# A change to a kernel

A Trainium2 kernel in Tile. Each change is traced through the code before it is run; then its result is given, and at the end why.

## The inputs

From the reference program:

~~~python
D_MODEL = 1024
BATCH = 1
SEQ = 1024
DEPTH = 1
N_GROUPS = 4
GROUP_W = D_MODEL // N_GROUPS
MIX_W = N_GROUPS * GROUP_W
HEADS = 4
HEAD_DIM = GROUP_W // HEADS
Q_BLOCK = 128
EPS = 1e-6
NSA_KV_DIM = HEAD_DIM
CMP_LEN = 32
CMP_STRIDE = 16
CMP_HIDDEN = 256
SLC_BLOCK = 64
SLC_TOPK = 16
WINDOW = 512
N_NSA_BRANCH = 3
DIFF_QK_DIM = HEAD_DIM // 2
DIFF_V_DIM = HEAD_DIM
RET_CHUNK = 128
SSM_HEAD_DIM = HEAD_DIM
SSM_HEADS = GROUP_W // SSM_HEAD_DIM
SSM_GROUPS = 2
SSM_STATE = 128
CONV_W = 4
CONV_CH = GROUP_W + 2 * SSM_GROUPS * SSM_STATE
SSM_CHUNK = 128
N_ALIBI_HEADS = 2 * HEADS
IN_W = sum(w for _, w in IN_LAYOUT)
kernel_name = "hymba_nsa_diff_retnet_ssd_trunk"
_first_inputs = setup_inputs
_narrow_inputs = setup_inputs
~~~

The reference program's inputs, by name, type and shape:

~~~text
x: float32 [1, 1024, 1024]
norm_w: float32 [1, 1024]
w_in: float32 [1, 1024, 3984]
w_out: float32 [1, 1024, 1024]
nsa_pe_k: float32 [1, 32, 64]
nsa_pe_v: float32 [1, 32, 64]
nsa_w_ck1: float32 [1, 2048, 256]
nsa_w_ck2: float32 [1, 256, 64]
nsa_w_cv1: float32 [1, 2048, 256]
nsa_w_cv2: float32 [1, 256, 64]
diff_lam_q1: float32 [1, 32]
diff_lam_k1: float32 [1, 32]
diff_lam_q2: float32 [1, 32]
diff_lam_k2: float32 [1, 32]
diff_subln_w: float32 [1, 64]
ret_gn_w: float32 [1, 256]
ssm_conv_w: float32 [1, 4, 768]
ssm_conv_b: float32 [1, 768]
ssm_dt_bias: float32 [1, 4]
ssm_A_log: float32 [1, 4]
ssm_D: float32 [1, 4]
ssm_norm_w: float32 [1, 256]
final_norm_w: float32 [1024]
~~~

## The kernel

This version passes the check below.

~~~python
import math
from contextlib import ExitStack
import numpy as np
import concourse.bass as bass
import concourse.tile as tile
from concourse import mybir
from concourse._compat import with_exitstack
F32 = mybir.dt.float32
F32R = mybir.dt.float32r
BF16 = mybir.dt.bfloat16
AF = mybir.ActivationFunctionType
ALU = mybir.AluOpType
AX = mybir.AxisListType.X
PSUM = bass.MemoryType.PSUM
S = 1024
D = 1024
P = 128
NT = S // P
NK = D // P
EPS = 1e-6
LAM_INIT = 0.8 - 0.6 * math.exp(-0.3 * 0)
NEG = -3.0e38
WINDOW = 512
PRIO = 3000
NSA_SLOPES = [2.0 ** (-(2 * i + 1)) for i in range(4)]
DIFF_SLOPES = [2.0 ** (-(2 * i + 2)) for i in range(4)]
OFF = {}
_o = 0
for _n, _w in (("nsa_q", 256), ("k_cmp", 64), ("v_cmp", 64), ("k_slc", 64), ("v_slc", 64),
               ("k_win", 64), ("v_win", 64), ("gate", 12), ("nsa_z", 256), ("diff_q", 256),
               ("diff_k", 256), ("diff_v", 256), ("diff_z", 256), ("ret_q", 256), ("ret_k", 256),
               ("ret_v", 256), ("ret_z", 256), ("ssm_z", 256), ("xbc", 768), ("dt", 4)):
    OFF[_n] = _o
    _o += _w
def shape_constants():
    f = np.float32
    p = np.arange(P)
    t = np.arange(S)
    causal = np.where(p[None, :] > p[:, None], NEG, 0.0)
    lower = np.where(p[None, :] > p[:, None], 0.0, NEG)
    causal_t = np.where(p[:, None] > p[None, :], NEG, 0.0)
    n = np.arange(64)
    cmpm = np.where((16 * n[None, None, :] + 31 <= (np.arange(NT)[None, :, None] * P + p[:, None, None]))
                    & (n < 63)[None, None, :], 0.0, NEG)
    masks = np.concatenate([causal, lower, causal_t, cmpm.reshape(P, -1)], axis=1)
    tri = np.concatenate([np.eye(P), (p[:, None] <= p[None, :]), (p[:, None] > p[None, :])], axis=1)
    lg = np.log(1.0 - 2.0 ** (-5.0 - np.arange(4)))
    rel = p[None, :] - p[:, None]
    dec = np.where(rel[:, None, :] >= 0, np.exp(lg[None, :, None] * np.maximum(rel, 0)[:, None, :]), 0.0) / 8.0
    head_of = np.stack([(2 * j + (p >= 64)) for j in range(2)], axis=1)
    xi = np.exp(lg[head_of][:, :, None] * (p[None, None, :] + 1.0)) / 8.0
    zeta = np.exp(lg[None, :] * (P - 1.0 - p[:, None]))
    cd = np.exp(lg[head_of] * P)
    ret = np.concatenate([dec.reshape(P, -1), xi.reshape(P, -1), zeta, cd], axis=1)
    kaug = np.zeros((64, S))
    kaug[0] = t
    kaug[1] = 1.0
    kaugc = np.zeros((64, 64))
    kaugc[0, :63] = 16 * n[:63] + 15.5
    kaugc[1] = 1.0
    qaug = np.zeros((8, 64, S))
    for i, s in enumerate(NSA_SLOPES + DIFF_SLOPES):
        qaug[i, 0] = s
        qaug[i, 1] = -s * t
    return {"c_masks": masks.astype(f), "c_tri": tri.astype(f), "c_ret": ret.astype(f),
            "c_kaug": kaug.astype(f), "c_kaugc": kaugc.astype(f), "c_qaug": qaug.astype(f)}
def merge(*streams):
    live = [[g, float(n), 0] for g, n in streams]
    while live:
        s = min(live, key=lambda e: e[2] / e[1])
        try:
            next(s[0])
            s[2] += 1
        except StopIteration:
            live.remove(s)
def run(g):
    for _ in g:
        pass
def chain(*gens):
    for g in gens:
        yield from g
@with_exitstack
def hybrid_trunk_kernel(ctx: ExitStack, tc: tile.TileContext, a, out, dbg=None):
    nc = tc.nc
    V, A, T, G, SP = nc.vector, nc.scalar, nc.tensor, nc.gpsimd, nc.sync
    pool = ctx.enter_context(tc.tile_pool(name="sb", bufs=1))
    psum = ctx.enter_context(tc.tile_pool(name="ps", bufs=1, space=PSUM))
    dram = ctx.enter_context(tc.tile_pool(name="dr", bufs=1, space=bass.MemoryType.DRAM))
    RINGS = dict(wraw=(1, 4352), whi=(2, 4352), wlo=(2, 4352), ev=(4, 2048), P=(6, 4096), pth=(2, 2048),
                 ptl=(2, 2048), t=(6, 1024), sm=(32, 64), cin=(2, 2080), ch=(3, 1536))
    SLOTS = dict(h=16, b=13)
    rings = {n: pool.ring(b * sz, name="r_" + n) for n, (b, sz) in RINGS.items()}
    slots = {n: [pool.ring(4096, name=f"s_{n}{i}") for i in range(c)]
             for n, c in SLOTS.items()}
    held = {}
    uid = [0]
    def sb(tag, shape, dt=F32):
        uid[0] += 1
        name = f"{tag}{uid[0]}"
        if tag in rings:
            return rings[tag].tile(shape, dt, name=name, padded_shape=[P] + list(shape[1:]))
        assert slots[tag], tag + " has no free slot"
        s = slots[tag].pop(0)
        t = s.tile(shape, dt, name=name)
        held[t.tensor.name] = (tag, s)
        return t
    def free(*tiles):
        for t in tiles:
            tag, s = held.pop(t.tensor.name)
            slots[tag].append(s)
    def const(name, shape, dt=F32):
        return pool.tile(shape, dt, name=name, tag=name, bufs=1)
    PSB = dict(S=3, PT=2, O=1, mm=1, R=1)
    def ps(tag, shape):
        uid[0] += 1
        return psum.tile(shape, F32, name=f"{tag}{uid[0]}", tag=tag, bufs=PSB[tag])
    def bc(ap, n):
        return ap[:, :, None].to_broadcast([ap.shape[0], ap.shape[1], n])
    tri = const("tri", [P, 3, P])
    SP.dma_start(tri, a["c_tri"].rearrange("p (a b) -> p a b", a=3))
    ident, tri_le, tri_gt = tri[:, 0, :], tri[:, 1, :], tri[:, 2, :]
    rows = sb("t", [P, P])
    NVEC = [("norm_w", 8), ("nsa_pe_k", 16), ("nsa_pe_v", 16), ("ssm_conv_w", 24), ("ssm_conv_b", 6),
            ("ssm_norm_w", 2), ("ret_gn_w", 2)]
    vofs, r = {}, 0
    for n, cnt in NVEC:
        vofs[n] = r
        src = a[n][0]
        if len(src.shape) == 1:
            src = src.rearrange("(r c) -> r c", c=P)
        elif src.shape[1] == 64:
            src = src.rearrange("(r two) c -> r (two c)", two=2)
        else:
            src = src.rearrange("w (r c) -> (w r) c", c=P)
        SP.dma_start(rows[r:r + cnt, :], src)
        r += cnt
    vofs["subln"] = r
    for s in range(2):
        SP.dma_start(rows[r:r + 1, 64 * s:64 * s + 64], a["diff_subln_w"])
    r += 1
    nvec = r
    x = a["x"][0]
    xt = []
    for t in range(NT):
        xx = sb("P", [P, D])
        SP.dma_start(xx, x[t * P:(t + 1) * P, :])
        xt.append(xx)
        if t == 3:
            break
    pv = ps("mm", [P, P])
    T.transpose(pv[:, :nvec], rows[:nvec, :], ident[:nvec, :nvec])
    vec = const("vec", [P, nvec])
    V.tensor_copy(vec, pv[:, :nvec])
    def vcol(name, i):
        return vec[:, vofs[name] + i:vofs[name] + i + 1]
    mhalf = const("mhalf", [P, 32])
    G.memset(mhalf, -0.5)
    def rsqrt_mean(dst, ssq, n):
        V.tensor_scalar(dst, ssq, 1.0 / n, EPS, op0=ALU.mult, op1=ALU.add)
        G.tensor_tensor(dst, dst, mhalf[:, :dst.shape[-1]], op=ALU.pow)
    h_hi = [sb("h", [P, S], F32R) for _ in range(NK)]
    h_lo = [sb("h", [P, S], F32R) for _ in range(NK)]
    for u in range(2):
        for t in range(4 * u, 4 * u + 4):
            if u:
                xx = sb("P", [P, D])
                SP.dma_start(xx, x[t * P:(t + 1) * P, :])
                xt.append(xx)
            sq = sb("b", [P, D])
            ss = sb("sm", [P, 2])
            A.activation(sq, xt[t], AF.Square, accum_out=ss[:, 0:1])
            free(sq)
            rsqrt_mean(ss[:, 1:2], ss[:, 0:1], D)
            V.tensor_scalar(xt[t], xt[t], ss[:, 1:2], None, op0=ALU.mult)
        for k in range(NK):
            pt = ps("PT", [P, 512])
            for q in range(4):
                T.transpose(pt[:, q * P:(q + 1) * P], xt[4 * u + q][:, k * P:(k + 1) * P], ident)
            hs = slice(u * 512, u * 512 + 512)
            A.activation(h_hi[k][:, hs], pt, AF.Copy, scale=vcol("norm_w", k))
            V.scalar_tensor_tensor(h_lo[k][:, hs], pt, vcol("norm_w", k), h_hi[k][:, hs].bitcast(F32),
                                   op0=ALU.mult, op1=ALU.subtract)
    mk = const("mk", [P, 3 * P + NT * 64], BF16)
    mkf = sb("b", [P, 3 * P + NT * 64])
    SP.dma_start(mkf, a["c_masks"])
    G.tensor_scalar(mk, mkf, 1.0, 0.0, op0=ALU.mult, op1=ALU.add)
    free(mkf)
    m_causal, m_lower, m_causal_t = mk[:, 0:P], mk[:, P:2 * P], mk[:, 2 * P:3 * P]
    m_cmp = mk[:, 3 * P:].rearrange("p (i n) -> p i n", n=64)
    ident_bf = const("ident_bf", [P, P], BF16)
    V.tensor_copy(ident_bf, ident)
    ones = const("ones", [P, P])
    G.memset(ones, 1.0)
    cret = const("cret", [P, 512 + 256 + 4 + 2])
    SP.dma_start(cret, a["c_ret"])
    c_dec, c_xi, c_zeta, c_cd = cret[:, 0:512], cret[:, 512:768], cret[:, 768:772], cret[:, 772:774]
    w_in = a["w_in"][0].rearrange("(k p) c -> p k c", p=P)
    w_out = a["w_out"][0].rearrange("(k p) c -> p k c", p=P)
    def weights(w, cols):
        c = sum(n for _, n in cols)
        step = 8 if c <= 128 else 4
        parts = []
        for k0 in range(0, NK, step):
            raw = sb("wraw", [P, step, c])
            o = 0
            for off, n in cols:
                SP.dma_start(raw[:, :, o:o + n], w[:, k0:k0 + step, off:off + n])
                o += n
            hi = sb("whi", [P, step, c], F32R)
            lo = sb("wlo", [P, step, c], F32R)
            A.activation(hi, raw, AF.Copy)
            G.tensor_tensor(lo, raw, hi.bitcast(F32), op=ALU.subtract)
            parts.append((hi, lo))
        return [(parts[k // step][0][:, k % step, :], parts[k // step][1][:, k % step, :]) for k in range(NK)]
    def proj_t(cols, evac):
        w = weights(w_in, cols)
        for u in range(2):
            hs = slice(u * 512, u * 512 + 512)
            p = ps("mm", [P, 512])
            for k in range(NK):
                T.matmul(p, w[k][0], h_hi[k][:, hs], start=(k == 0), stop=False)
                T.matmul(p, w[k][1], h_hi[k][:, hs], start=False, stop=False)
                T.matmul(p, w[k][0], h_lo[k][:, hs], start=False, stop=(k == NK - 1))
                if k == 3:
                    yield
            evac(u, p)
            yield
    def proj_n(cols, evac):
        c = sum(n for _, n in cols)
        w = weights(w_in, cols)
        for t in range(NT):
            hs = slice(t * P, (t + 1) * P)
            p = ps("mm", [P, c])
            for k in range(NK):
                T.matmul(p, h_hi[k][:, hs], w[k][0], start=(k == 0), stop=False)
                T.matmul(p, h_hi[k][:, hs], w[k][1], start=False, stop=False)
                T.matmul(p, h_lo[k][:, hs], w[k][0], start=False, stop=(k == NK - 1))
            evac(t, p)
            yield
    def split(hi, lo, src, scale=1.0):
        A.activation(hi, src, AF.Copy, scale=scale)
        if scale == 1.0:
            V.tensor_tensor(lo, src, hi.bitcast(F32), op=ALU.subtract)
        else:
            V.scalar_tensor_tensor(lo, src, scale, hi.bitcast(F32), op0=ALU.mult, op1=ALU.subtract)
    def move(dst, src):
        SP.dma_start(dst.bitcast(F32), src.bitcast(F32))
    gates = const("gates", [P, NT, 12])
    dtraw = const("dtraw", [P, NT, 4])
    d_vd = dram.tile([P, 4, NT, P], F32R, name="d_vd")
    def evac_n1(t, p):
        st = sb("ev", [P, 4, P], F32R)
        pv = p[:, 0:256].rearrange("p (h d) -> p h d", h=4)
        split(st[:, :, 0:64], st[:, :, 64:128], pv)
        move(d_vd[:, :, t, :], st)
        V.tensor_copy(gates[:, t, :], p[:, 256:268])
        V.tensor_copy(dtraw[:, t, :], p[:, 268:272])
    lamt = sb("t", [P, 4, 32])
    for i, n in enumerate(("diff_lam_q1", "diff_lam_k1", "diff_lam_q2", "diff_lam_k2")):
        SP.dma_start(lamt[:, i, :], a[n].to_broadcast([P, 32]))
    lam = const("lam", [P, 4])
    V.tensor_tensor(lamt[:, 0:3:2, :], lamt[:, 0:3:2, :], lamt[:, 1:4:2, :], op=ALU.mult)
    V.tensor_reduce(lam[:, 0:2], lamt[:, 0:3:2, :], axis=AX, op=ALU.add)
    A.activation(lam[:, 0:2], lam[:, 0:2], AF.Exp)
    V.tensor_tensor(lam[:, 2:3], lam[:, 1:2], lam[:, 0:1], op=ALU.subtract)
    V.tensor_scalar(lam[:, 2:3], lam[:, 2:3], -LAM_INIT, None, op0=ALU.add)
    neglam = lam[:, 2:3]
    d_kaug = dram.tile([64, S], F32R, name="d_kaug")
    d_qaug = dram.tile([8, 64, S], F32R, name="d_qaug")
    G.dma_start(d_kaug, a["c_kaug"])
    G.dma_start(d_qaug, a["c_qaug"])
    qa, ka, vd = {}, {}, {}
    def stack_store(name, n):
        return dram.tile([2, n, S], F32R, name=name)
    d_dq, d_dk, d_nq = (stack_store("d_" + n, 256) for n in ("dq", "dk", "nq"))
    d_nk = stack_store("d_nk", P)
    def evac_split(store, j, scale=1.0):
        def f(u, p):
            hi, lo = sb("ev", [P, 512], F32R), sb("ev", [P, 512], F32R)
            split(hi, lo, p, scale)
            for i, e in enumerate((hi, lo)):
                move(store[i, j * P:(j + 1) * P, u * 512:u * 512 + 512], e)
        return f
    def load_diff(h):
        vd[h] = sb("b", [P, NT, P], F32R)
        move(vd[h], d_vd[:, h])
        for m in range(2):
            rs = slice(64 * h + 32 * m, 64 * h + 32 * m + 32)
            q, k = sb("b", [P, S], F32R), sb("b", [P, S], F32R)
            qa[h, m], ka[h, m] = q, k
            for i, (a_, b_) in enumerate(((0, 0), (0, 1), (1, 0))):
                ds_ = slice(32 * i, 32 * i + 32)
                move(k[ds_, :], d_dk[b_, rs, :])
                move(q[ds_, :], d_dq[a_, rs, :])
            move(q[96:128, :], d_qaug[4 + h, 0:32, :])
            move(k[96:128, :], d_kaug[0:32, :])
    def score_chunks(c0, c1):
        while c0 < c1:
            e = min(c1, (c0 // 512 + 1) * 512)
            yield c0, e
            c0 = e
    def softmax_row(n, score, st, m, dst):
        banks = []
        for ci, (c0, c1) in enumerate(score_chunks(0, n)):
            s = ps("S", [P, 512])
            score(s[:, :c1 - c0], c0, c1)
            V.tensor_reduce(st[:, 8 + ci:9 + ci], s[:, :c1 - c0], axis=AX, op=ALU.max, negate=True)
            banks.append((s, c0, c1))
        nm = st[:, 8:9]
        if len(banks) == 2:
            nm = st[:, 10:11]
            V.tensor_tensor(nm, st[:, 8:9], st[:, 9:10], op=ALU.min)
        for ci, (s, c0, c1) in enumerate(banks):
            A.activation(dst[:, c0:c1], s[:, :c1 - c0], AF.Exp, bias=nm, scale=1.0,
                         accum_out=st[:, (11 + ci if len(banks) == 2 else 2 + m):(12 + ci if len(banks) == 2 else 3 + m)])
        if len(banks) == 2:
            V.tensor_tensor(st[:, 2 + m:3 + m], st[:, 11:12], st[:, 12:13], op=ALU.add)
    def transposed_pv(o, blocks, first, last):
        done = 0
        i = 0
        while i < len(blocks):
            grp, cols = [], 0
            while i < len(blocks) and cols + len(blocks[i][1]) * P <= 512:
                grp.append((blocks[i], cols))
                cols += len(blocks[i][1]) * P
                i += 1
            kk = grp[0][0][0].shape[0]
            pt = ps("PT", [P, 512])
            for (vv, pb), c in grp:
                for n, (_, blk) in enumerate(pb):
                    T.transpose(pt[:kk, c + n * P:c + n * P + P], blk, ident)
            hi, lo = sb("pth", [P, 512], F32R), sb("ptl", [P, 512], F32R)
            split(hi[:kk, :cols], lo[:kk, :cols], pt[:kk, :cols])
            for (vv, pb), c in grp:
                w = len(pb) * P
                oc = slice(pb[0][0], pb[0][0] + w)
                done += 1
                T.matmul(o[:, oc], vv, hi[:kk, c:c + w], start=(first and done == 1), stop=False)
                T.matmul(o[:, oc], vv, lo[:kk, c:c + w], start=False, stop=(last and done == len(blocks)))
            yield
    r0 = const("r0", [P, NT, 4])
    y_diff = {}
    def diff_head(h):
        j, h2 = divmod(h, 2)
        if h == 0:
            load_diff(0)
        if h2 == 0:
            y_diff[j] = sb("b", [P, S])
        for ip in range(4):
            if ip == 2 and h < 3:
                need("diff1" if h else "diff0")
                load_diff(h + 1)
            pair = (2 * ip, 2 * ip + 1)
            pa = []
            for i in pair:
                n = (i + 1) * P
                st, st2 = sb("sm", [P, 16]), sb("sm", [P, 16])
                pm = []
                for m in range(2):
                    def score(s, c0, c1):
                        T.matmul(s, qa[h, m][:, i * P:(i + 1) * P], ka[h, m][:, c0:c1], start=True, stop=(c1 < n))
                        if c1 == n:
                            T.matmul(s[:, i * P - c0:n - c0], ident_bf, m_causal, start=False, stop=True)
                    pp = sb("P", [P, S])
                    softmax_row(n, score, st if m == 0 else st2, m, pp)
                    pm.append(pp)
                V.tensor_copy(st[:, 3:4], st2[:, 3:4])
                V.tensor_scalar(st[:, 2:4], st[:, 2:4], 1e-30, None, op0=ALU.max)
                V.reciprocal(st[:, 4:6], st[:, 2:4])
                V.tensor_copy(r0[:, i, h:h + 1], st[:, 4:5])
                V.scalar_tensor_tensor(st[:, 6:7], st[:, 5:6], neglam, st[:, 2:3], op0=ALU.mult, op1=ALU.mult)
                V.scalar_tensor_tensor(pm[0][:, :n], pm[1][:, :n], st[:, 6:7], pm[0][:, :n],
                                       op0=ALU.mult, op1=ALU.add)
                pa.append(pm[0])
                yield
            o = ps("O", [P, 256])
            blocks = []
            for kb in range(pair[1] + 1):
                pb = [(n * P, pa[n][:, kb * P:(kb + 1) * P]) for n in range(2) if kb <= pair[n]]
                blocks.append((vd[h][:, kb, :], pb))
            yield from transposed_pv(o, blocks, True, True)
            tmp = sb("t", [P, 256])
            hs = slice(h2 * 64, h2 * 64 + 64)
            A.activation(tmp[hs, :], o[64:128, :], AF.Copy)
            V.tensor_tensor(y_diff[j][hs, ip * 256:(ip + 1) * 256], o[0:64, :], tmp[hs, :], op=ALU.add)
            yield
        free(qa[h, 0], qa[h, 1], ka[h, 0], ka[h, 1], vd[h])
    d_diff = dram.tile([S, 256], F32, name="d_diff")
    d_ret = dram.tile([S, 256], F32, name="d_ret")
    d_ssm = dram.tile([S, 256], F32, name="d_ssm")
    def diff_finish(j):
        hs = slice(2 * j, 2 * j + 2)
        for t in range(NT):
            p = ps("R", [P, P])
            T.transpose(p, y_diff[j][:, t * P:(t + 1) * P], ident)
            y, sq, st = sb("t", [P, 2, 64]), sb("t", [P, 2, 64]), sb("sm", [P, 8])
            V.tensor_tensor(y, p.rearrange("p (h d) -> p h d", h=2), bc(r0[:, t, hs], 64), op=ALU.mult)
            G.tensor_tensor(sq, y, y, op=ALU.mult)
            V.tensor_reduce(st[:, 0:2], sq, axis=AX, op=ALU.add)
            rsqrt_mean(st[:, 4:6], st[:, 0:2], 64)
            V.tensor_tensor(y, y, bc(st[:, 4:6], 64), op=ALU.mult)
            SP.dma_start(d_diff[t * P:(t + 1) * P, j * P:(j + 1) * P].rearrange("p (h d) -> p h d", h=2), y)
            yield
        free(y_diff[j])
    dtt = const("dtt", [P, 10, 32])
    ex = const("ex", [P, 3, 32])
    hst = const("hst", [P, 2, P])
    dskip = const("dskip", [P, 4])
    cwh = const("cwh", [P, 30])
    def ssd_prep():
        b = const("ssmb", [P, 8])
        SP.dma_start(b[:, 0:4], a["ssm_dt_bias"].to_broadcast([P, 4]))
        SP.dma_start(b[:, 4:8], a["ssm_A_log"].to_broadcast([P, 4]))
        SP.dma_start(dskip, a["ssm_D"].to_broadcast([P, 4]))
        V.tensor_scalar(cwh, vec[:, vofs["ssm_conv_w"]:vofs["ssm_conv_w"] + 30], 0.5, None, op0=ALU.mult)
        A.activation(b[:, 4:8], b[:, 4:8], AF.Exp)
        V.tensor_scalar(b[:, 4:8], b[:, 4:8], -1.0, None, op0=ALU.mult)
        u, w, e, r, s, s2, acc, dt, da, dd = [dtt[:, i, :] for i in range(10)]
        def hb(ap):
            return ap[:, None, :].to_broadcast([P, NT, 4])
        def v3(ap):
            return ap.rearrange("p (c h) -> p c h", h=4)
        V.tensor_tensor(v3(u), dtraw, hb(b[:, 0:4]), op=ALU.add)
        V.scalar_tensor_tensor(w, u, -1.0, u, op0=ALU.mult, op1=ALU.max)
        A.activation(e, w, AF.Exp, scale=-1.0)
        V.tensor_scalar(w, e, 2.0, None, op0=ALU.add)
        V.reciprocal(r, w)
        V.tensor_tensor(s, e, r, op=ALU.mult)
        V.tensor_tensor(s2, s, s, op=ALU.mult)
        V.tensor_scalar(acc, s2, 1.0 / 17, None, op0=ALU.mult)
        for d in (15, 13, 11, 9, 7, 5, 3):
            V.scalar_tensor_tensor(acc, acc, 1.0 / d, s2, op0=ALU.add, op1=ALU.mult)
        V.scalar_tensor_tensor(acc, acc, 1.0, s, op0=ALU.add, op1=ALU.mult)
        V.tensor_scalar(w, u, 0.0, None, op0=ALU.max)
        V.scalar_tensor_tensor(dt, acc, 2.0, w, op0=ALU.mult, op1=ALU.add)
        V.tensor_tensor(v3(da), v3(dt), hb(b[:, 4:8]), op=ALU.mult)
        p = ps("R", [P, 96])
        T.matmul(p[:, 0:32], tri_le, da, start=True, stop=True)
        T.matmul(p[:, 32:64], tri_gt, da, start=True, stop=True)
        T.matmul(p[:, 64:96], ones, da, start=True, stop=True)
        A.activation(ex, p.rearrange("p (a c) -> p a c", a=3), AF.Exp)
        V.tensor_tensor(dd, dt, ex[:, 1, :], op=ALU.mult)
        V.memset(hst, 0.0)
        yield
    d_conv = dram.tile([6, P, S], F32, name="d_conv")
    def evac_conv(i):
        st = {}
        def f(u, p):
            cin = sb("cin", [P, 516])
            if u == 0:
                V.memset(cin[:, 0:4], 0.0)
            else:
                V.tensor_copy(cin[:, 0:4], st["cin"][:, 512:516])
            st["cin"] = cin
            A.activation(cin[:, 4:516], p, AF.Copy)
            acc = sb("ev", [P, 512])
            A.activation(acc, cin[:, 4:516], AF.Identity, bias=cwh[:, 24 + i:25 + i], scale=cwh[:, 18 + i:19 + i])
            for w in range(3):
                V.scalar_tensor_tensor(acc, cin[:, 1 + w:513 + w], cwh[:, 6 * w + i:6 * w + i + 1],
                                       acc, op0=ALU.mult, op1=ALU.add)
            th = sb("ev", [P, 512])
            A.activation(th, acc, AF.Tanh)
            V.scalar_tensor_tensor(acc, th, 1.0, acc, op0=ALU.add, op1=ALU.mult)
            SP.dma_start(d_conv[i, :, u * 512:u * 512 + 512], acc)
        return f
    def ssd_group(g):
        dt, da, dd = dtt[:, 7, :], dtt[:, 8, :], dtt[:, 9, :]
        for c in range(NT):
            cs = slice(c * P, (c + 1) * P)
            hc = slice(c * 4 + 2 * g, c * 4 + 2 * g + 2)
            ch = sb("ch", [P, 3, P])
            SP.dma_start(ch, d_conv[g:6:2, :, cs].rearrange("a p c -> p a c"))
            xT, bT, cT = ch[:, 0, :], ch[:, 1, :], ch[:, 2, :]
            p1 = ps("R", [P, 384])
            T.transpose(p1[:, 0:128], xT, ident)
            T.transpose(p1[:, 128:256], bT, ident)
            T.matmul(p1[:, 256:384], bT, cT, start=True, stop=True)
            xb = sb("t", [P, 3, P])
            A.activation(xb, p1.rearrange("p (a c) -> p a c", a=3), AF.Copy)
            xn = xb[:, 0, :].rearrange("p (h d) -> p h d", h=2)
            xs = sb("t", [P, 2, 2, 64])
            V.tensor_tensor(xs[:, 0], xn, bc(dt[:, hc], 64), op=ALU.mult)
            G.tensor_tensor(xs[:, 1], xn, bc(dd[:, hc], 64), op=ALU.mult)
            tr = sb("t", [P, 2, P])
            for h in range(2):
                V.tensor_scalar(tr[:, h, :], tri_le, da[:, c * 4 + 2 * g + h:c * 4 + 2 * g + h + 1], None,
                                op0=ALU.mult)
            p2 = ps("R", [P, 2, P])
            T.matmul(p2, tri_gt, tr, start=True, stop=False)
            T.matmul(p2, ident_bf, m_causal_t[:, None, :].to_broadcast([P, 2, P]), start=False, stop=True)
            seg = sb("t", [P, 2, P])
            A.activation(seg, p2, AF.Exp)
            V.tensor_tensor(seg, xb[:, 2:3, :].to_broadcast([P, 2, P]), seg, op=ALU.mult)
            p3 = ps("R", [P, 384])
            T.matmul(p3[:, 128:256], cT, hst[:, g, :], start=True, stop=True)
            T.matmul(p3[:, 256:384], xb[:, 1, :], xs[:, 1], start=True, stop=True)
            for h in range(2):
                T.matmul(p3[:, h * 64:h * 64 + 64], seg[:, h, :], xs[:, 0, h, :], start=True, stop=True)
            hv = hst[:, g, :].rearrange("p (h d) -> p h d", h=2)
            V.tensor_tensor(hv, hv, bc(ex[:, 2, hc], 64), op=ALU.mult)
            V.tensor_tensor(hst[:, g, :], hst[:, g, :], p3[:, 256:384], op=ALU.add)
            y = sb("t", [P, 2, 2, 64])
            V.tensor_tensor(y[:, 0], p3[:, 128:256].rearrange("p (h d) -> p h d", h=2), bc(ex[:, 0, hc], 64),
                            op=ALU.mult)
            G.tensor_tensor(y[:, 1], xn, bc(dskip[:, 2 * g:2 * g + 2], 64), op=ALU.mult)
            G.tensor_tensor(y[:, 0], y[:, 0], y[:, 1], op=ALU.add)
            V.tensor_tensor(y[:, 0], p3[:, 0:128].rearrange("p (h d) -> p h d", h=2), y[:, 0], op=ALU.add)
            SP.dma_start(d_ssm[cs, g * P:(g + 1) * P].rearrange("p (h d) -> p h d", h=2), y[:, 0])
            yield
    d_rqk = dram.tile([2, 2, P, S], F32, name="d_rqk")
    d_rv = dram.tile([S, 256], F32, name="d_rv")
    def evac_rqk(i, j):
        def f(u, p):
            e = sb("ev", [P, 512])
            A.activation(e, p, AF.Copy)
            SP.dma_start(d_rqk[i, j, :, u * 512:u * 512 + 512], e)
        return f
    def evac_rv(t, p):
        e = sb("ev", [P, 256])
        A.activation(e, p, AF.Copy)
        SP.dma_start(d_rv[t * P:(t + 1) * P, :], e)
    sbd = const("sbd", [P, P])
    def ret_pair(j):
        V.memset(sbd, 0.0)
        for c in range(NT):
            cs = slice(c * P, (c + 1) * P)
            ch = sb("ch", [P, 3, P])
            SP.dma_start(ch[:, 0:2, :], d_rqk[:, j, :, cs].rearrange("a p c -> p a c"))
            SP.dma_start(ch[:, 2, :], d_rv[cs, j * P:(j + 1) * P])
            q, k, v = ch[:, 0, :], ch[:, 1, :], ch[:, 2, :]
            v3 = v.rearrange("p (h d) -> p h d", h=2)
            w = sb("t", [P, 2, P])
            p1 = ps("R", [P, 2, P])
            T.transpose(p1[:, 1, :], k, ident)
            for h in range(2):
                hs = slice(64 * h, 64 * h + 64)
                pw = p1[:, 0, :] if h == 0 else ps("PT", [P, P])
                T.matmul(pw, k[hs, :], q[hs, :], start=True, stop=True)
                V.tensor_tensor(w[:, h, :], pw, c_dec[:, 256 * j + P * h:256 * j + P * h + P], op=ALU.mult)
            kv = sb("t", [P, 2, P])
            A.activation(kv[:, 0, :], p1[:, 1, :], AF.Copy)
            G.tensor_tensor(kv[:, 1, :].rearrange("p (h d) -> p h d", h=2), v3, bc(c_zeta[:, 2 * j:2 * j + 2], 64),
                            op=ALU.mult)
            qx = sb("t", [P, P])
            G.tensor_tensor(qx, q, c_xi[:, j * P:(j + 1) * P], op=ALU.mult)
            p2 = ps("R", [P, 2, P])
            T.matmul(p2[:, 0, :], qx, sbd, start=True, stop=False)
            for h in range(2):
                T.matmul(p2[:, 0, 64 * h:64 * h + 64], w[:, h, :], v[:, 64 * h:64 * h + 64],
                         start=False, stop=(h == 1))
            T.matmul(p2[:, 1, :], kv[:, 0, :], kv[:, 1, :], start=True, stop=True)
            for h in range(2):
                hs = slice(64 * h, 64 * h + 64)
                V.scalar_tensor_tensor(sbd[hs, hs], sbd[hs, hs], c_cd[hs, j:j + 1], p2[hs, 1, hs],
                                       op0=ALU.mult, op1=ALU.add)
            o = sb("t", [P, 2, 2, 64])
            st = sb("sm", [P, 8])
            pv = p2[:, 0, :].rearrange("p (h d) -> p h d", h=2)
            V.tensor_reduce(st[:, 0:2], pv, axis=AX, op=ALU.add)
            V.tensor_scalar(st[:, 0:2], st[:, 0:2], 1.0 / 64, None, op0=ALU.mult)
            V.tensor_tensor(o[:, 0], pv, bc(st[:, 0:2], 64), op=ALU.subtract)
            G.tensor_tensor(o[:, 1], o[:, 0], o[:, 0], op=ALU.mult)
            V.tensor_reduce(st[:, 2:4], o[:, 1], axis=AX, op=ALU.add)
            rsqrt_mean(st[:, 4:6], st[:, 2:4], 64)
            V.tensor_tensor(o[:, 0], o[:, 0], bc(st[:, 4:6], 64), op=ALU.mult)
            SP.dma_start(d_ret[cs, j * P:(j + 1) * P].rearrange("p (h d) -> p h d", h=2), o[:, 0])
            yield
    q1, q2, k1, k2 = {}, {}, {}, {}
    vvs = {}
    d_vs = dram.tile([2, P, NT, P], F32R, name="d_vs")
    def load_nsa_k(n):
        bs = slice(64, 128) if n == "win" else slice(0, 64)
        k1[n], k2[n] = sb("b", [P, S], F32R), sb("b", [P, S], F32R)
        move(k1[n][0:64, :], d_nk[0, bs, :])
        move(k1[n][64:128, :], d_nk[1, bs, :])
        move(k2[n][0:64, :], d_nk[0, bs, :])
        move(k2[n][64:128, :], d_kaug)
    def evac_nsa_v(u, p):
        vt = sb("ev", [P, 512])
        A.activation(vt, p, AF.Copy)
        pt = ps("PT", [P, 4, P])
        for t in range(4):
            T.transpose(pt[:, t, :], vt[:, t * P:(t + 1) * P], ident)
        for b, n in enumerate(("slc", "win")):
            e = sb("ev", [P, 4, P], F32R)
            split(e[:, :, 0:64], e[:, :, 64:128], pt[:, :, b * 64:b * 64 + 64])
            move(d_vs[b, :, 4 * u:4 * u + 4, :], e)
    def load_nsa_v():
        for b, n in enumerate(("slc", "win")):
            vvs[n] = sb("b", [P, NT, P], F32R)
            move(vvs[n], d_vs[b])
    def load_nsa_q(h):
        q1[h], q2[h] = sb("b", [P, S], F32R), sb("b", [P, S], F32R)
        hs = slice(64 * h, 64 * h + 64)
        move(q1[h][0:64, :], d_nq[0, hs, :])
        move(q1[h][64:128, :], d_nq[0, hs, :])
        move(q2[h][0:64, :], d_nq[1, hs, :])
        move(q2[h][64:128, :], d_qaug[h])
    d_kv = dram.tile([P, S], F32, name="d_kv")
    def evac_cmp(u, p):
        ev = sb("ev", [P, 512])
        A.activation(ev, p, AF.Copy)
        SP.dma_start(d_kv[:, u * 512:u * 512 + 512], ev)
    k1c = const("k1c", [P, 64], F32R)
    k2c = const("k2c", [P, 64], F32R)
    vvc = const("vvc", [64, P], F32R)
    def compress():
        w2, hid = const("cw2", [P, 2, 64]), const("chid", [P, 2, 64])
        G.dma_start(k2c[64:128, :], a["c_kaugc"])
        for n in "kv":
            blk = sb("b", [P, 16, 64])
            ks = sb("b", [P, S])
            rows_ = slice(0, 64) if n == "k" else slice(64, 128)
            SP.dma_start(ks[0:64, :], d_kv[rows_, :])
            SP.dma_start(ks[64:128, 0:1023], d_kv[rows_, 1:1024])
            V.memset(blk[:, :, 63:64], 0.0)
            src = ks[:, 0:1008].rearrange("p (n l) -> p n l", l=16)
            pe = vofs["nsa_pe_" + n]
            w1 = a["nsa_w_c%s1" % n][0].rearrange("(j p) c -> p j c", p=P)
            SP.dma_start(w2, a["nsa_w_c%s2" % n][0].rearrange("(j p) c -> p j c", p=P))
            for jj in range(16):
                if jj < 8:
                    s = src[:, :, 2 * jj:2 * jj + 1]
                else:
                    s = ks[:, 16:1024].rearrange("p (n l) -> p n l", l=16)[:, :, 2 * jj - 16:2 * jj - 15]
                G.tensor_scalar(blk[:, jj, 0:63], s.rearrange("p n l -> p (n l)"),
                                vec[:, pe + jj:pe + jj + 1], 1.0, op0=ALU.add, op1=ALU.mult)
            free(ks)
            yield
            for half in range(2):
                p = ps("R", [P, 64])
                for q in range(2):
                    wt = sb("b", [P, 8, P])
                    SP.dma_start(wt, w1[:, 8 * q:8 * q + 8, half * P:(half + 1) * P])
                    for jj in range(8):
                        T.matmul(p, wt[:, jj, :], blk[:, 8 * q + jj, :], start=(q + jj == 0),
                                 stop=(q == 1 and jj == 7))
                    free(wt)
                th = sb("t", [P, 2, 64])
                A.activation(th[:, 0, :], p, AF.Tanh, scale=0.5)
                V.tensor_scalar(th[:, 0, :], th[:, 0, :], 0.5, 0.5, op0=ALU.mult, op1=ALU.add)
                V.tensor_tensor(hid[:, half, :], p, th[:, 0, :], op=ALU.mult)
                yield
            free(blk)
            p = ps("R", [P, 64])
            if n == "k":
                for half in range(2):
                    T.matmul(p[0:64, :], w2[:, half, :], hid[:, half, :], start=(half == 0), stop=(half == 1))
                split(k1c[0:64, :], k2c[0:64, :], p[0:64, :])
                move(k1c[64:128, :], k2c[0:64, :])
                A.activation(k2c[0:64, :], p[0:64, :], AF.Copy)
            else:
                for half in range(2):
                    T.matmul(p[0:64, :], hid[:, half, :], w2[:, half, :], start=(half == 0), stop=(half == 1))
                split(vvc[:, 0:64], vvc[:, 64:128], p[0:64, :])
            yield
    y_nsa = {}
    def gate_prep():
        A.activation(gates, gates, AF.Tanh, scale=0.5)
        V.tensor_scalar(gates, gates, 0.5, 0.5, op0=ALU.mult, op1=ALU.add)
        yield
    def nsa_pair(hp):
        y_nsa[hp] = sb("b", [P, S])
        for i in range(NT):
            qs = slice(i * P, (i + 1) * P)
            heads = (2 * hp, 2 * hp + 1)
            o = ps("O", [P, 256])
            st = sb("sm", [P, 8])
            s = ps("S", [P, 2, 64])
            T.matmul(s, ident_bf, m_cmp[:, i:i + 1, :].to_broadcast([P, 2, 64]), start=True, stop=False)
            for n, h in enumerate(heads):
                T.matmul(s[:, n, :], q1[h][:, qs], k1c, start=False, stop=False)
                T.matmul(s[:, n, :], q2[h][:, qs], k2c, start=False, stop=(n == 1))
            V.tensor_reduce(st[:, 0:2], s, axis=AX, op=ALU.max, negate=True)
            V.tensor_scalar(st[:, 0:2], st[:, 0:2], 1e30, None, op0=ALU.min)
            pc = sb("t", [P, 2, 64])
            for n in range(2):
                A.activation(pc[:, n, :], s[:, n, :], AF.Exp, bias=st[:, n:n + 1], scale=1.0,
                             accum_out=st[:, 2 + n:3 + n])
            V.tensor_scalar(st[:, 2:4], st[:, 2:4], 1e-30, None, op0=ALU.max)
            V.reciprocal(st[:, 4:6], st[:, 2:4])
            V.tensor_tensor(st[:, 4:6], st[:, 4:6], gates[:, i, 6 * hp:6 * hp + 6:3], op=ALU.mult)
            V.tensor_tensor(pc, pc, bc(st[:, 4:6], 64), op=ALU.mult)
            yield from transposed_pv(o, [(vvc, [(n * P, pc[:, n, :]) for n in range(2)])], True, False)
            for bi, b in enumerate(("win", "slc")):
                b0 = max(0, i - 4) if b == "win" else 0
                n = (i + 1 - b0) * P
                st, st2 = sb("sm", [P, 16]), sb("sm", [P, 16])
                pp = []
                for m, h in enumerate(heads):
                    def score(s, c0, c1):
                        kc = slice(b0 * P + c0, b0 * P + c1)
                        lower = b == "win" and i >= 4 and c0 == 0
                        diag = c1 == n
                        T.matmul(s, q1[h][:, qs], k1[b][:, kc], start=True, stop=False)
                        T.matmul(s, q2[h][:, qs], k2[b][:, kc], start=False, stop=not (lower or diag))
                        if lower:
                            T.matmul(s[:, 0:P], ident_bf, m_lower, start=False, stop=not diag)
                        if diag:
                            T.matmul(s[:, n - P - c0:n - c0], ident_bf, m_causal, start=False, stop=True)
                    pt = sb("P", [P, S])
                    softmax_row(n, score, st if m == 0 else st2, m, pt)
                    pp.append(pt)
                V.tensor_copy(st[:, 3:4], st2[:, 3:4])
                V.tensor_scalar(st[:, 2:4], st[:, 2:4], 1e-30, None, op0=ALU.max)
                V.reciprocal(st[:, 4:6], st[:, 2:4])
                gi = 6 * hp + (2 if b == "win" else 1)
                V.tensor_tensor(st[:, 4:6], st[:, 4:6], gates[:, i, gi:gi + 4:3], op=ALU.mult)
                for m in range(2):
                    (G if m else V).tensor_scalar(pp[m][:, :n], pp[m][:, :n], st[:, 4 + m:5 + m], 1.0, op0=ALU.mult,
                                                  op1=ALU.mult)
                yield
                blocks = [(vvs[b][:, b0 + kb, :], [(m * P, pp[m][:, kb * P:(kb + 1) * P]) for m in range(2)])
                          for kb in range(n // P)]
                yield from transposed_pv(o, blocks, False, b == "slc")
            tmp = sb("t", [P, P])
            for m in range(2):
                hs = slice(m * 64, m * 64 + 64)
                A.activation(tmp[hs, :], o[64:128, m * P:(m + 1) * P], AF.Copy)
                V.tensor_tensor(y_nsa[hp][hs, qs], o[0:64, m * P:(m + 1) * P], tmp[hs, :], op=ALU.add)
            yield
        for h in (2 * hp, 2 * hp + 1):
            free(q1[h], q2[h])
        if hp == 1:
            for b in ("win", "slc"):
                free(k1[b], k2[b], vvs[b])
    z = {}
    d_z = dram.tile([6, P, S], F32, name="d_z")
    def evac_z(ct):
        def f(u, p):
            th = sb("ev", [P, 512])
            A.activation(th, p, AF.Tanh, scale=0.5)
            V.scalar_tensor_tensor(th, th, 1.0, p, op0=ALU.add, op1=ALU.mult)
            SP.dma_start(d_z[ct, :, u * 512:u * 512 + 512], th)
        return f
    d_zs = dram.tile([S, 256], F32, name="d_zs")
    def evac_zs(t, p):
        th = sb("t", [P, 256])
        A.activation(th, p, AF.Tanh, scale=0.5)
        V.scalar_tensor_tensor(th, th, 1.0, p, op0=ALU.add, op1=ALU.mult)
        SP.dma_start(d_zs[t * P:(t + 1) * P, :], th)
    mix_hi, mix_lo = {}, {}
    def mix_tiles(ct):
        mix_hi[ct], mix_lo[ct] = sb("h", [P, S], F32R), sb("h", [P, S], F32R)
    def gated_split(ct, us, src, scal):
        pr = sb("ev", [P, 512])
        SP.dma_start(pr, d_z[ct, :, us])
        V.scalar_tensor_tensor(pr, src, scal, pr, op0=ALU.mult, op1=ALU.mult)
        A.activation(mix_hi[ct][:, us], pr, AF.Copy)
        G.tensor_tensor(mix_lo[ct][:, us], pr, mix_hi[ct][:, us].bitcast(F32), op=ALU.subtract)
    def mix_nsa(hp):
        mix_tiles(hp)
        for u in range(2):
            us = slice(u * 512, u * 512 + 512)
            gated_split(hp, us, y_nsa[hp][:, us], 0.5)
            yield
        free(y_nsa[hp])
    def mix_rows(base, src, scal):
        for j in range(2):
            mix_tiles(base + j)
        wv = const("wv%d" % base, [P, 2])
        for j in range(2):
            s, f = scal(j)
            V.tensor_scalar(wv[:, j:j + 1], s, f, None, op0=ALU.mult)
        for u in range(2):
            us = slice(u * 512, u * 512 + 512)
            yr = sb("b", [P, 4, 256])
            SP.dma_start(yr, src[us, :].rearrange("(t p) c -> p t c", p=P))
            if base == 6:
                zr = sb("b", [P, 4, 256])
                SP.dma_start(zr, d_zs[us, :].rearrange("(t p) c -> p t c", p=P))
                V.scalar_tensor_tensor(yr, yr, 0.5, zr, op0=ALU.mult, op1=ALU.mult)
                st = sb("sm", [P, 8])
                for t in range(4):
                    A.activation(zr[:, t, :], yr[:, t, :], AF.Square, accum_out=st[:, t:t + 1])
                rsqrt_mean(st[:, 4:8], st[:, 0:4], 256)
                V.tensor_tensor(yr, yr, bc(st[:, 4:8], 256), op=ALU.mult)
                free(zr)
            for j in range(2):
                p = ps("PT", [P, 512])
                for t in range(4):
                    T.transpose(p[:, t * P:(t + 1) * P], yr[:, t, j * P:(j + 1) * P], ident)
                if base == 6:
                    A.activation(mix_hi[6 + j][:, us], p, AF.Copy, scale=wv[:, j:j + 1])
                    V.scalar_tensor_tensor(mix_lo[6 + j][:, us], p, wv[:, j:j + 1],
                                           mix_hi[6 + j][:, us].bitcast(F32), op0=ALU.mult, op1=ALU.subtract)
                else:
                    gated_split(base + j, us, p, wv[:, j:j + 1])
                yield
            free(yr)
    def out_proj():
        fw = sb("b", [P, D])
        SP.dma_start(fw, a["final_norm_w"][None, :].to_broadcast([P, D]))
        res = [sb("P" if t < 5 else "b", [P, D]) for t in range(NT)]
        for t in range(NT):
            SP.dma_start(res[t], x[t * P:(t + 1) * P, :])
        sq = [const("osq%d" % t, [P, 8]) for t in range(NT)]
        for c in range(4):
            w = weights(w_out, [(c * 256, 256)])
            cs = slice(c * 256, c * 256 + 256)
            for t in range(NT):
                hs = slice(t * P, (t + 1) * P)
                p = ps("mm" if t % 2 else "O", [P, 256])
                for k in range(NK):
                    T.matmul(p, mix_hi[k][:, hs], w[k][0], start=(k == 0), stop=False)
                    T.matmul(p, mix_hi[k][:, hs], w[k][1], start=False, stop=False)
                    T.matmul(p, mix_lo[k][:, hs], w[k][0], start=False, stop=(k == NK - 1))
                V.tensor_tensor(res[t][:, cs], p, res[t][:, cs], op=ALU.add)
                junk = sb("t", [P, 256])
                A.activation(junk, res[t][:, cs], AF.Square, accum_out=sq[t][:, c:c + 1])
                if c == 3:
                    V.tensor_reduce(sq[t][:, 4:5], sq[t][:, 0:4], axis=AX, op=ALU.add)
                    rsqrt_mean(sq[t][:, 5:6], sq[t][:, 4:5], D)
                    V.scalar_tensor_tensor(res[t], res[t], sq[t][:, 5:6], fw, op0=ALU.mult, op1=ALU.mult)
                    SP.dma_start(out[0, hs, :], res[t])
                yield
    def cols(name, i=0):
        return [(OFF[name] + i * P, P)]
    def pt(name, j, evac):
        return proj_t(cols(name, j), evac)
    run(proj_n([(OFF["diff_v"], 256), (OFF["gate"], 12), (OFF["dt"], 4)], evac_n1))
    run(pt("diff_q", 0, evac_split(d_dq, 0, 32.0 ** -0.5)))
    run(pt("diff_k", 0, evac_split(d_dk, 0)))
    done = set()
    def projections():
        run(ssd_prep())
        run(gate_prep())
        yield from pt("diff_q", 1, evac_split(d_dq, 1, 32.0 ** -0.5))
        yield from pt("diff_k", 1, evac_split(d_dk, 1))
        done.add("diff1")
        for i in (0, 2, 4):
            yield from pt("xbc", i, evac_conv(i))
        done.add("conv0")
        yield from proj_t([(OFF["k_cmp"], 128)], evac_cmp)
        done.add("cmp")
        yield from proj_t([(OFF["k_slc"], 64), (OFF["k_win"], 64)], evac_split(d_nk, 0))
        yield from pt("nsa_q", 0, evac_split(d_nq, 0, 0.125))
        yield from proj_t([(OFF["v_slc"], 64), (OFF["v_win"], 64)], evac_nsa_v)
        yield from pt("nsa_q", 1, evac_split(d_nq, 1, 0.125))
        done.add("nsa")
        for i in (1, 3, 5):
            yield from pt("xbc", i, evac_conv(i))
        done.add("conv1")
        yield from proj_n([(OFF["ret_v"], 256)], evac_rv)
        for j in range(2):
            yield from pt("ret_q", j, evac_rqk(0, j))
            yield from pt("ret_k", j, evac_rqk(1, j))
        done.add("ret")
        yield from proj_n([(OFF["ssm_z"], 256)], evac_zs)
        for ct, n in ((4, "ret_z"), (2, "diff_z"), (0, "nsa_z")):
            for j in range(2):
                yield from pt(n, j, evac_z(ct + j))
    proj = projections()
    done.add("diff0")
    def need(what):
        while what not in done:
            with tc.high_priority(offset=-PRIO):
                next(proj)
    def attention():
        for h in range(4):
            yield from diff_head(h)
            if h % 2:
                yield from diff_finish(h // 2)
        need("nsa")
        for n in ("win", "slc"):
            load_nsa_k(n)
        load_nsa_v()
        for hp in range(2):
            load_nsa_q(2 * hp)
            load_nsa_q(2 * hp + 1)
            while "compressed" not in done:
                next(rec)
            yield from nsa_pair(hp)
    def recurrent():
        need("conv0")
        yield from ssd_group(0)
        need("cmp")
        yield from compress()
        done.add("compressed")
        need("conv1")
        yield from ssd_group(1)
        need("ret")
        yield from ret_pair(0)
        yield from ret_pair(1)
    def lifted(g, offset):
        while True:
            with tc.high_priority(offset=offset):
                try:
                    next(g)
                except StopIteration:
                    return
            yield
    rec = recurrent()
    merge((lifted(attention(), PRIO), 250), (lifted(rec, PRIO), 60), (proj, 108))
    free(*h_hi, *h_lo)
    run(mix_rows(6, d_ssm, lambda j: (vcol("ssm_norm_w", j), 1.0)))
    run(mix_rows(4, d_ret, lambda j: (vcol("ret_gn_w", j), 0.5)))
    run(mix_rows(2, d_diff, lambda j: (vcol("subln", 0), 0.5 * (1.0 - LAM_INIT))))
    for hp in range(2):
        run(mix_nsa(hp))
    run(out_proj())
_INS = ["x", "norm_w", "w_in", "w_out", "nsa_pe_k", "nsa_pe_v", "nsa_w_ck1", "nsa_w_ck2", "nsa_w_cv1",
        "nsa_w_cv2", "diff_lam_q1", "diff_lam_k1", "diff_lam_q2", "diff_lam_k2", "diff_subln_w", "ret_gn_w",
        "ssm_conv_w", "ssm_conv_b", "ssm_dt_bias", "ssm_A_log", "ssm_D", "ssm_norm_w", "final_norm_w"]
def kernel(**inputs):
    import concourse.bacc as bacc
    from concourse.bass_utils import run_bass_kernel_spmd
    nc = bacc.Bacc("TRN2", target_bir_lowering=False, num_devices=1)
    arrays, aps = {}, {}
    given = {n: np.ascontiguousarray(inputs[n]) for n in _INS}
    given.update(shape_constants())
    for n, v in given.items():
        arrays[f"in_{n}_dram"] = v
        aps[n] = nc.dram_tensor(f"in_{n}_dram", v.shape, mybir.dt.from_np(v.dtype), kind="ExternalInput").ap()
    out = nc.dram_tensor("out_0_dram", (1, S, D), F32, kind="ExternalOutput").ap()
    with tile.TileContext(nc) as tc:
        hybrid_trunk_kernel(tc, aps, out)
    r = run_bass_kernel_spmd(nc, [arrays], core_ids=[0])
    return r.results[0]["out_0_dram"]
~~~

## The check

Each version is built for the chip and then run in the instruction-level simulator with its race detector on. The run must end, and the outputs must be finite and agree with the reference within bounds. A version can fail by a data race, a semaphore race, a deadlock, NaN or inf, wrong values, a read of memory that it has not written, or a refusal by the build. The simulator fills memory that was never written with NaN and refuses most reads of bytes that still belong to an earlier tile. Tile gives a tile its slot at its first write; tiles of one tag take their slots in the order in which the code first writes them, while other ready work may be reordered; a deadlock over slots is found when the kernel is built. The race detector takes semaphore waits and drains, with what follows from them, as order. Queue order serves between TensorE's matmuls and transposes, except in the row-tile case below; on another engine it does not order a compute instruction's write after an earlier compute instruction's read, whatever the distance. It also counts as data races, when nothing orders them, two engines on one PSUM bank and 32-partition quadrant, reads included; two matmuls from different row tiles of one tiling mode into one bank and quadrant; and two Pool instructions in which different Q7 cores both read or both write the same 16 partitions, the cores being counted from each operand's start partition. A wait on an engine's compute instruction covers its earlier compute instructions. Most reads of SBUF or PSUM bytes last written under another tensor's name are refused, padding included.

## Change 1, to the kernel above

~~~diff
--- before.py
+++ after.py
@@ -87,7 +87,7 @@
     psum = ctx.enter_context(tc.tile_pool(name="ps", bufs=1, space=PSUM))
     dram = ctx.enter_context(tc.tile_pool(name="dr", bufs=1, space=bass.MemoryType.DRAM))
     RINGS = dict(wraw=(1, 4352), whi=(2, 4352), wlo=(2, 4352), ev=(4, 2048), P=(6, 4096), pth=(2, 2048),
-                 ptl=(2, 2048), t=(6, 1024), sm=(32, 64), cin=(2, 2080), ch=(3, 1536))
+                 ptl=(2, 2048), t=(5, 1024), sm=(16, 32), sma=(10, 64), ta=(2, 1024), cin=(2, 2080), ch=(3, 1536))
     SLOTS = dict(h=16, b=13)
     rings = {n: pool.ring(b * sz, name="r_" + n) for n, (b, sz) in RINGS.items()}
     slots = {n: [pool.ring(4096, name=f"s_{n}{i}") for i in range(c)]
@@ -354,7 +354,7 @@
             pa = []
             for i in pair:
                 n = (i + 1) * P
-                st, st2 = sb("sm", [P, 16]), sb("sm", [P, 16])
+                st, st2 = sb("sma", [P, 16]), sb("sma", [P, 16])
                 pm = []
                 for m in range(2):
                     def score(s, c0, c1):
@@ -379,7 +379,7 @@
                 pb = [(n * P, pa[n][:, kb * P:(kb + 1) * P]) for n in range(2) if kb <= pair[n]]
                 blocks.append((vd[h][:, kb, :], pb))
             yield from transposed_pv(o, blocks, True, True)
-            tmp = sb("t", [P, 256])
+            tmp = sb("ta", [P, 256])
             hs = slice(h2 * 64, h2 * 64 + 64)
             A.activation(tmp[hs, :], o[64:128, :], AF.Copy)
             V.tensor_tensor(y_diff[j][hs, ip * 256:(ip + 1) * 256], o[0:64, :], tmp[hs, :], op=ALU.add)
@@ -393,7 +393,7 @@
         for t in range(NT):
             p = ps("R", [P, P])
             T.transpose(p, y_diff[j][:, t * P:(t + 1) * P], ident)
-            y, sq, st = sb("t", [P, 2, 64]), sb("t", [P, 2, 64]), sb("sm", [P, 8])
+            y, sq, st = sb("ta", [P, 2, 64]), sb("ta", [P, 2, 64]), sb("sma", [P, 8])
             V.tensor_tensor(y, p.rearrange("p (h d) -> p h d", h=2), bc(r0[:, t, hs], 64), op=ALU.mult)
             G.tensor_tensor(sq, y, y, op=ALU.mult)
             V.tensor_reduce(st[:, 0:2], sq, axis=AX, op=ALU.add)
@@ -665,7 +665,7 @@
             qs = slice(i * P, (i + 1) * P)
             heads = (2 * hp, 2 * hp + 1)
             o = ps("O", [P, 256])
-            st = sb("sm", [P, 8])
+            st = sb("sma", [P, 8])
             s = ps("S", [P, 2, 64])
             T.matmul(s, ident_bf, m_cmp[:, i:i + 1, :].to_broadcast([P, 2, 64]), start=True, stop=False)
             for n, h in enumerate(heads):
@@ -673,7 +673,7 @@
                 T.matmul(s[:, n, :], q2[h][:, qs], k2c, start=False, stop=(n == 1))
             V.tensor_reduce(st[:, 0:2], s, axis=AX, op=ALU.max, negate=True)
             V.tensor_scalar(st[:, 0:2], st[:, 0:2], 1e30, None, op0=ALU.min)
-            pc = sb("t", [P, 2, 64])
+            pc = sb("ta", [P, 2, 64])
             for n in range(2):
                 A.activation(pc[:, n, :], s[:, n, :], AF.Exp, bias=st[:, n:n + 1], scale=1.0,
                              accum_out=st[:, 2 + n:3 + n])
@@ -685,7 +685,7 @@
             for bi, b in enumerate(("win", "slc")):
                 b0 = max(0, i - 4) if b == "win" else 0
                 n = (i + 1 - b0) * P
-                st, st2 = sb("sm", [P, 16]), sb("sm", [P, 16])
+                st, st2 = sb("sma", [P, 16]), sb("sma", [P, 16])
                 pp = []
                 for m, h in enumerate(heads):
                     def score(s, c0, c1):
@@ -713,7 +713,7 @@
                 blocks = [(vvs[b][:, b0 + kb, :], [(m * P, pp[m][:, kb * P:(kb + 1) * P]) for m in range(2)])
                           for kb in range(n // P)]
                 yield from transposed_pv(o, blocks, False, b == "slc")
-            tmp = sb("t", [P, P])
+            tmp = sb("ta", [P, P])
             for m in range(2):
                 hs = slice(m * 64, m * 64 + 64)
                 A.activation(tmp[hs, :], o[64:128, m * P:(m + 1) * P], AF.Copy)
@@ -735,7 +735,7 @@
         return f
     d_zs = dram.tile([S, 256], F32, name="d_zs")
     def evac_zs(t, p):
-        th = sb("t", [P, 256])
+        th = sb("ev", [P, 256])
         A.activation(th, p, AF.Tanh, scale=0.5)
         V.scalar_tensor_tensor(th, th, 1.0, p, op0=ALU.add, op1=ALU.mult)
         SP.dma_start(d_zs[t * P:(t + 1) * P, :], th)
~~~

### Trace

1. Hunks in diff order.
- RINGS: `t` goes from 6×1024 = 6144 to 5×1024 = 5120 bytes per partition. `sm` goes from 32×64 = 2048 to 16×32 = 512. New rings are `sma` 10×64 = 640 and `ta` 2×1024 = 2048.
- `diff_head`: `st, st2` move to `sma` (64 bytes each), and `tmp` [P,256] moves to `ta` (1024 bytes).
- `diff_finish`: `y, sq` move to `ta` (512 each), `st` to `sma` (32).
- `nsa_pair`: the compressed-branch `st` moves to `sma`, `pc` to `ta` (512), branch `st, st2` to `sma`, `tmp` [P,P] to `ta` (512).
- `evac_zs`: `th` [P,256] moves from `t` to `ev` (1024 in an 8192-byte ring).
- No PSUM tag, semaphore, engine or index changes.

2. Space. Unchanged rings: wraw 4352, whi 8704, wlo 8704, ev 8192, P 24576, pth 4096, ptl 4096, cin 4160, ch 4608, together 71488. Altered rings: 5120+512+640+2048 = 8320, against 8192 before. Slots: 29×4096 = 118784. Rings and slots give 198592.
Constants, rounded up to 32 bytes: tri 1536, vec (75 columns) 320, mhalf 128, mk 1792, ident_bf 256, ones 512, cret 3104, gates 384, dtraw 128, lam 32, r0 128, dtt 1280, ex 384, hst 1024, dskip 32, cwh 128, ssmb 32, sbd 512, k1c 256, k2c 256, vvc 512, cw2 512, chid 512, three wv 96, eight osq 256. These sum to 14112.
The total is 212704. The Trainium skill's SBUF page gives 224 KiB less 16 KiB of scratch, 208 KiB = 212992. The sum is below that, so the printed allocations fit.

3. Does every remaining `sm` tile suit the smaller ring? The remaining users are `ss` [P,2] at load, `st` [P,8] in `ret_pair` and `st` [P,8] in `mix_rows`. Each is at most 32 bytes, and only a few live together. In the load, the chain from `accum_out=ss[:, 0:1]` to the scaling of `xt[t]` retires each one. 512 bytes suffice.

4. Can `sma` block itself? In `diff_head` with ip = 0, i = 0, the pair takes 128 bytes. Its last reader is the `scalar_tensor_tensor` that takes `st[:, 6:7]`, ahead of the next pair's first write. For i = 1 another 128 are taken. The last trip, i = 7, has the same shape, with bank columns up to 12 inside 16. In `nsa_pair`, 32 bytes for the first `st` plus 128 for each branch give 288 even if all were live, under 640. An end skip wastes at most 32 bytes. No cycle arises.

5. Can `ta` block itself? `diff_head` uses one 1024-byte `tmp`, finished by the add into `y_diff`. `diff_finish` uses 512+512 per t, so two trips fill 2048; the third waits for the first `y`'s output DMA, which depends on nothing later. In `nsa_pair`, `pc` is read by `transposed_pv` before `tmp` is first written. These users need at most 1024 live bytes per trip. The ring serves.

6. Does `evac_zs` in `ev` disturb anything? `th` is written whole over [P,256] by Tanh, then updated by the Vector instruction, then stored from `th` itself. `evac_zs` belongs to `proj_n([(OFF["ssm_z"], 256)], ...)`, in the same projection stream as the other `ev` users. Its release needs only its own store. The operands remain legal: one PSUM input `p` and one SBUF input `th`.

7. The shrunken `t` ring must still carry the recurrent stream. Bytes in `ssd_group`, per chunk: `xb = sb("t", [P, 3, P])` is 1536; `xs` [P,2,2,64] is 1024; `tr` [P,2,P] is 1024; `seg` [P,2,P] is 1024; `y` [P,2,2,64] is 1024. In sequence that is 5632 bytes. The old ring held 6144; the new one holds 5120.
Does `xb` have to survive until `y` exists? `xn = xb[:, 0, :].rearrange(...)` is a view of `xb`. Its last read is `G.tensor_tensor(y[:, 1], xn, bc(dskip[...]))`, an instruction that writes `y`. Therefore `xb` and `y` must both hold space, whichever of the two `y` writes goes first.

8. Placing the first chunk from ring offset 0: xb 0–1535, xs 1536–2559, tr 2560–3583, seg 3584–4607. Only 512 bytes remain, so `y` goes round to 0–1023, onto `xb`. The first write, `V.tensor_tensor(y[:, 0], p3[:, 128:256]...)`, needs `xb` released. That release needs the Pool read of `xn`, which itself needs `y`'s space and follows its allocation. The two wait on each other.
Does the start offset rescue it? Earlier `rows` and `lamt` take 512 each, so a start at 1024 is likely: xb 1024–2559, xs 2560–3583, tr 3584–4607, then 512 bytes are skipped, seg 0–1023, y 1024–2047, again onto `xb`. Even without a skip, five consecutive tiles of 5632 bytes wrap a 5120-byte ring onto the first. A middle chunk c = 4 and the last c = 7 ask for the same sizes.

9. Could `y` reuse the space of `tr`, dead after the `p2` matmul? A first-fit store could do that, but a ring advances in order and `tr` sits behind `xb`. The body of `pool.ring` is not printed, so this is the one uncertainty. The old numbers agree with in-order advance: 5632 plus one 512-byte end skip is exactly 6144.

10. Other `t` users, briefly. `ret_pair` takes w 1024, kv 1024, qx 512, o 1024 = 3584, within 5120 even with a skip. `compress` uses 512-byte `th` tiles. `out_proj` uses one 1024-byte `junk` per step. Only `ssd_group` exceeds the ring.

11. Weighing: no new race or value change appears, and space fits. The first fault to be met is the slot cycle in `ssd_group(0)`, first chunk, between `xb` and `y`; with in-order rings it holds for every start offset and schedule. The forecast is a deadlock found at build. The remaining chance of a pass lies in a ring that can hand out freed middle space.

Verdict before the run: it deadlocks (chance of passing: 14 in 100).

### Result

The version deadlocked.

~~~text
DeadlockException: Deadlock detected!
Tile b590_3101 (needed by I-3109, InstDMACopy from kernel.py::247) is waiting for a slot of tag 's_b1_93_2' of pool 'sb' (bufs=1); live tiles on the bytes of that tag's free slots: b106_789.
Tile b580_3046 (needed by I-3047, InstDMACopy from kernel.py::634) is waiting for a slot of tag 's_b0_92_3' of pool 'sb' (bufs=1); live tiles on the bytes of that tag's free slots: b430_2351.
Tile b933_4737 (needed by I-4741, InstDMACopy from kernel.py::247) is waiting for a slot of tag 's_b12_104_2' of pool 'sb' (bufs=1); live tiles on the bytes of that tag's free slots: b404_2233.
Tile t177_1267 (needed by I-1269, InstTensorTensor from kernel.py::505) is waiting for a slot of tag 'r_t_70_6' of pool 'sb' (bufs=1); live tiles on the bytes of that tag's free slots: t171_1246.
Tile R198_1359 (needed by I-1360, InstMatmult from kernel.py::475) is waiting for a slot of tag 'R' of pool 'ps' (bufs=1); all of that tag's slots are held by R176_1260.
Tile ch300_1800 (needed by I-1801, InstDMACopy from kernel.py::472) is waiting for a slot of tag 'r_ch_75_4' of pool 'sb' (bufs=1); live tiles on the bytes of that tag's free slots: ch197_1357.
Tile ch324_1903 (needed by I-1904, InstDMACopy from kernel.py::472) is waiting for a slot of tag 'r_ch_75_5' of pool 'sb' (bufs=1); live tiles on the bytes of that tag's free slots: ch225_1474.
Tile ch354_2026 (needed by I-2027, InstDMACopy from kernel.py::472) is waiting for a slot of tag 'r_ch_75_6' of pool 'sb' (bufs=1); live tiles on the bytes of that tag's free slots: ch265_1651.
Tile b455_2481 (needed by I-2482, InstDMACopy from kernel.py::634) is waiting for a slot of tag 's_b9_101_3' of pool 'sb' (bufs=1); live tiles on the bytes of that tag's free slots: b454_2471.
Tile b932_4736 (needed by I-4738, InstDMACopy from kernel.py::247) is waiting for a slot of tag 's_b8_100_2' of pool 'sb' (bufs=1); live tiles on the bytes of that tag's free slots: b402_2223.
[cut]
~~~

## Trying a fix

Steps 7 to 9 found this fault. In the first chunk of `ssd_group(0)`, t177 is `y` and t171 is `xb` on ring `r_t`. The lines for b590 and R198 belong to other tiles. `t` needs 6144 bytes; `ta` has 1024 to give.

~~~diff
--- before.py
+++ after.py
@@ -88,5 +88,5 @@
     dram = ctx.enter_context(tc.tile_pool(name="dr", bufs=1, space=bass.MemoryType.DRAM))
     RINGS = dict(wraw=(1, 4352), whi=(2, 4352), wlo=(2, 4352), ev=(4, 2048), P=(6, 4096), pth=(2, 2048),
-                 ptl=(2, 2048), t=(5, 1024), sm=(16, 32), sma=(10, 64), ta=(2, 1024), cin=(2, 2080), ch=(3, 1536))
+                 ptl=(2, 2048), t=(6, 1024), sm=(16, 32), sma=(10, 64), ta=(1, 1024), cin=(2, 2080), ch=(3, 1536))
     SLOTS = dict(h=16, b=13)
     rings = {n: pool.ring(b * sz, name="r_" + n) for n, (b, sz) in RINGS.items()}
~~~

All `t` tiles are multiples of 512 bytes, so one chunk spans at most 5632 + 512 = 6144 from any start and `y` stops short of `xb`. `ta` holds 1024: one `tmp` of `diff_head`, `y` and `sq`, or `pc` and the later `tmp`. No reuse waits on a later use. The total stays 212704. A fault in `sm`, `sma` or `ev` that the deadlock hid is the remaining risk, and it looks small. Chance of passing: 92 in 100.

The patched version passed the check.

The pass confirms that 6144 bytes in `t` and 1024 in `ta` end the deadlock with no further fault in the check; the patched version was not run on a chip. The patch cures the fault for the check. It takes back the cut of `t` and the second `ta` block, so each later `diff_finish` trip waits for the previous trip's tiles. No run tested the `sm`, `sma` or `evac_zs` hunk alone.

## Why change 1 failed

The rule comes from the stated slot behaviour: a tile gets its space at its first write, and only once the earlier tile on those bytes is released. A tile that feeds an instruction writing the new one can never be that earlier tile. Before the change, `t=(6, 1024)` protected these lines: 5632 bytes and one end skip of 512 just fit, so `y` stopped short of `xb`.

On a chip. The build stops while the instructions are being ordered, so no program exists and nothing reaches a chip.

The trace in hindsight. The forecast was right. Step 8 decided it, resting on the sizes and the `xn` view in step 7. The instruction that the message shows waiting for `y`'s slot, at line 505, is the Pool write of `y[:, 1]`, which itself reads `xn`; step 8 takes the Vector write of `y[:, 0]`, first in the code, and step 7 allows for either. One false step: step 6 puts `evac_zs` "in the same projection stream as the other `ev` users", but `evac_n1` and the first two `evac_split` projections run before `projections()` starts, and `gated_split` uses `ev` after the merge. That did not affect the outcome, and the patched version keeps `evac_zs` in `ev` and passes. Step 9 rested on the unprinted body of `pool.ring`; the message supports its in-order reading, since `y` waits on `xb` and not on free middle bytes. The byte totals in steps 2, 7 and 10 recount correctly.

To carry over. When a ring is shrunk, add up its remaining users' tiles in order, end skips included, and check that no tile lands on an earlier one with a use, views included, that cannot run until the new tile has its space, such as an instruction that writes the new tile, or one that depends on such a write.
